# A change to a kernel

A Trainium2 kernel in raw Bass. Each change is traced through the code before it is run; then its result is given, and at the end why.

## The inputs

From the reference program:

~~~python
D_MODEL = 1024
BATCH = 1
SEQ = 512
DEPTH = 2
DEC_BATCH = 8
DEC_SEQ = 1
PAST_LEN = 1024
PAGE_SIZE = 128
ROPE_THETA = 10000.0
LN_EPS = 1e-5
NEG_INF = -1e30
ALPHA = (2 * DEPTH) ** 0.25
BETA = (8 * DEPTH) ** -0.25
N_EVEN = (DEPTH + 1) // 2
N_ODD = DEPTH // 2
WINDOW = 128
SWA_HEADS = 8
SWA_KV_HEADS = 2
SWA_HEAD_DIM = 64
SWA_GROUP = SWA_HEADS // SWA_KV_HEADS
RET_HEADS = 8
RET_DK = 64
RET_DV = 64
RET_CHUNK = 128
SWA_Q_W = SWA_HEADS * SWA_HEAD_DIM
SWA_KV_W = SWA_KV_HEADS * SWA_HEAD_DIM
RET_QK_W = RET_HEADS * RET_DK
RET_V_W = RET_HEADS * RET_DV
EVEN_SPLITS = (SWA_Q_W, SWA_KV_W, SWA_KV_W, RET_QK_W, RET_QK_W, RET_V_W, RET_V_W)
EVEN_IN_W = SWA_Q_W + 2 * SWA_KV_W + 2 * RET_QK_W + 2 * RET_V_W
EVEN_OUT_W = SWA_Q_W + RET_V_W
MLA_HEADS = 8
MLA_Q_RANK = 256
MLA_KV_RANK = 128
MLA_NOPE = 64
MLA_ROPE = 32
MLA_V = 64
MLA_IN_W = MLA_Q_RANK + MLA_KV_RANK + MLA_ROPE
MLA_ROW_W = MLA_KV_RANK + MLA_ROPE
Q_BLOCK = 128
N_MEM = 256
MEM_HEADS = 4
MOE_TOP_K = 2
~~~

The reference program's inputs, by name, type and shape:

~~~text
x_prompt: float32 [1, 512, 1024]
x_sample: float32 [8, 1, 1024]
mem_prompt: float32 [1, 256, 1024]
cache_swa_k: float32 [1, 8, 128, 2, 64]
cache_swa_v: float32 [1, 8, 128, 2, 64]
state_ret: float32 [1, 8, 8, 64, 64]
cache_mla: float32 [1, 80, 128, 160]
page_table: int32 [8, 8]
cache_mem_k: float32 [2, 8, 256, 4, 64]
cache_mem_v: float32 [2, 8, 256, 4, 64]
w_in_even: float32 [1, 1024, 2816]
swa_sink: float32 [1, 8]
ret_gn_g: float32 [1, 512]
ret_gn_b: float32 [1, 512]
w_out_even: float32 [1, 1024, 1024]
w_in_odd: float32 [1, 1024, 416]
mla_q_norm: float32 [1, 256]
mla_kv_norm: float32 [1, 128]
w_uq: float32 [1, 256, 768]
w_uk: float32 [1, 128, 8, 64]
w_uv: float32 [1, 128, 8, 64]
w_out_odd: float32 [1, 512, 1024]
w_mem_q: float32 [2, 1024, 256]
w_mem_k: float32 [2, 1024, 256]
w_mem_v: float32 [2, 1024, 256]
w_mem_o: float32 [2, 256, 1024]
moe_w_group: float32 [2, 1024, 4]
moe_b_group: float32 [2, 4]
moe_w_router: float32 [2, 1024, 16]
moe_b_router: float32 [2, 16]
moe_w_in: float32 [2, 16, 1024, 512]
moe_w_out: float32 [2, 16, 256, 1024]
ln_g: float32 [2, 3, 1024]
ln_b: float32 [2, 3, 1024]
~~~

## The kernel

This version passes the check below. Parts that the changes do not touch are left out, as marked.

~~~python
from contextlib import ExitStack
import numpy as np
import concourse.bass as bass
from concourse import mybir
F32 = mybir.dt.float32
I32 = mybir.dt.int32
U32 = mybir.dt.uint32
ALU = mybir.AluOpType
ACT = mybir.ActivationFunctionType
AX = mybir.AxisListType
P = 128
D = 1024
KD = D // P
SEQ = 512
DB = 8
T = SEQ + DB
# ... lines 17 to 27 left out
SLOTS = 5
ARENA = 20944
PIECE = 2048
EXTRA_SLOTS = 4
LATE_SLOTS = 2
ALL_SLOTS = SLOTS + EXTRA_SLOTS + LATE_SLOTS
GROUP = 32
CAP = 3 * GROUP
SPILL = 2 * T // (CAP + 1)
BLOCKS_M = NE * CAP // P
NB = BLOCKS_M + SPILL
SCATTERED = (BLOCKS_M, BLOCKS_M - 2)
PER_SPILL = ((4, 5), (9, 11))
# ... lines 41 to 47 stand in the diff
    f = np.float32
    pos = np.concatenate([np.arange(SEQ), np.full(DB, PAST)]).astype(f)
    inv64 = (f(10000.0) ** (-np.arange(0, 64, 2, dtype=f) / f(64))).astype(f)
    ang = (pos[None, :] * inv64[:, None]).astype(f)
    cos, sin = np.cos(ang).astype(f), np.sin(ang).astype(f)
    cos_f = np.tile(cos, (4, 1))
    sin_f = np.concatenate([-sin, sin, -sin, sin], 0)
    inv32 = (f(10000.0) ** (-np.arange(0, 32, 2, dtype=f) / f(32))).astype(f)
    ang2 = (pos[:, None] * inv32[None, :]).astype(f)
    c2, s2 = np.cos(ang2).astype(f), np.sin(ang2).astype(f)
    tab = np.zeros((NT * P, 64), f)
    tab[:T] = np.concatenate([c2, c2, -s2, s2], 1)
    rope_t = tab.reshape(NT, P, 64).transpose(1, 0, 2)
    q = np.arange(P)[:, None]
    s = np.arange(2 * P)[None, :]
    band = np.where((q + P - s >= 0) & (q + P - s < P), 0.0, NEG).astype(f)
    h = np.arange(8, dtype=f)
    lg = np.log1p(-np.exp2(f(-5.0) - h)).astype(f)
    by_bank = [0, 2, 4, 6, 1, 3, 5, 7]
    i = np.arange(P, dtype=f)
    diff = i[None, :] - i[:, None]
    decay = np.where(diff[:, None, :] >= 0,
                     np.exp(np.maximum(diff, 0)[:, None, :] * lg[None, :, None]), 0.0) * 0.125
    hp = (2 * np.arange(4)[None, :] + (np.arange(P) // 64)[:, None])
    qdec = np.exp((i[None, None, :] + 1) * lg[hp][:, :, None])
    kdec = np.exp((P - 1 - i)[:, None] * lg[None, :]) * 0.125
    sdec = np.exp(P * lg[hp])
# ... lines 75 to 81 stand in the diff
    token = 4 * np.arange(2)[None, :, None] + np.arange(P)[:, None, None] // 32
    small[:, OWN:OWN + 16] = np.where(token == np.arange(DB)[None, None, :], 0.0, NEG).reshape(P, 16)
    small[:8, 24:32] = vmask
    small[:, 32:36] = iota4
    small[:, 36:44] = -0.5
    small[:, IOTA:IOTA + P] = i
# ... lines 88 to 93 stand in the diff
    route[:, 0] = i[:, None] < i[None, :]
    route[:, 1] = 1.0
    before = np.arange(NE)[None, :] < np.arange(NE)[:, None]
    route[:, 2:4] = before.reshape(1, 2, P)
    return {
        "c_ident": np.eye(P, dtype=f),
        "c_cos": cos_f.astype(f), "c_sin": sin_f.astype(f),
        "c_rope": np.ascontiguousarray(rope_t, f),
        "c_band": band,
        "c_decay": np.ascontiguousarray(decay.astype(f)[:, by_bank]), "c_qdec": qdec.astype(f), "c_small": small,
        "c_route": route, "c_zeros": np.zeros((P, D), f),
# ... lines 105 to 108 left out
def sliding_steps(n):
    out = [("S", 0), ("S", 1), ("W", 0)]
    for i in range(n):
        out += [("T", i)] + ([("S", i + 2)] if i + 2 < n else []) + [("W", i + 1), ("O", i)]
    return out
def latent_steps(n):
    out = [("S", 0), ("S", 1)]
    for i in range(n):
        out += ([("S", i + 2)] if i + 2 < n else []) + [("T", i)] + ([("O", i - 1)] if i else [])
    return out + [("O", n - 1)]
SWA_WEAVE = [[("qr", 1)], [("qr", 2)], [("qr", 3)], [("kr", 0)], [("kr", 1)], [("kr", 2)], [("kr", 3)],
             [("vr", 0)], []]
SWA_SAMPLE = [("kwT",), ("vr", 1), ("swS",), ("g", 0), ("swR",), ("g", 1), ("vgs",), ("swT",), ("swO",)]
# ... lines 122 to 143 stand in the diff
    if name in ("skT", "retG", "sU", "sO", "sOt"):
        return (name, *rest)
    return (*norm_of.get(name, (name, l)), *rest)
PAGE_PE = keys("""pcT.0 pcT.1 pcT.2 pcT.3 pcT.4 pS.0 pcT.5 row.0 pcT.6 pcT.7 pS.1 row.1 pT.0 pTn.0 pT.1 pTn.1 pO.0 pO.1 pOt""")
PAGE_ACT = keys("""pcT.1 pcT.3 pcT.5 pcT.6 exp.0 exp.1 pT.0 pTn.0 pT.1 pTn.1 pO.0 pO.1""")
PAGE_DVE = keys("""pcT.0 pcT.2 pcT.4 max.0 pcT.7 scale.0 max.1 scale.1""")
# ... lines 150 to 203 left out
def decoder_step(nc, io, outs):
# ... lines 205 to 209 left out
    W = []
# ... lines 211 to 219 left out
    for i, last in enumerate(ein_last):
# ... lines 221 to 226 left out
    for l in range(DEPTH):
# ... lines 228 to 246 left out
        for e in range(NE):
            first, last = first_block(e), last_block(e)
# ... lines 249 to 260 left out
    for n, (name, src, shape, last) in enumerate(W):
# ... lines 262 to 266 left out
        before = held.setdefault(slot, [])
# ... lines 268 to 271 left out
    with ExitStack() as ctx:
        def sb(name, shape, dt=F32):
            return ctx.enter_context(nc.sbuf_tensor(name, shape, dt))
# ... lines 275 to 277 left out
        ring = sb("ring", [P, SLOTS, PIECE])
        x = sb("x", [P, NT, D])
        xT = sb("xT", [P, KD, T])
        oT = xT
        ident = sb("ident", [P, P])
        cosf = sb("cosf", [P, T])
        sinf = sb("sinf", [P, T])
        rope_t = sb("rope_t", [P, NT, 64])
# ... lines 286 to 292 stand in the diff
        slot_dest = sb("slot_dest", [P, NB], U32)
        spill = sb("spill", [1, 1 + SPILL], I32)
        lnb = sb("lnb", [P, 2, D])
        mkT = sb("mkT", [P, DEPTH, 2, 256])
        mv = sb("mv", [P, DEPTH, 2, 256])
        wr = sb("wr", [P, DEPTH, KD, 32])
        rb = sb("rb", [P, DEPTH, 20])
        ptab = sb("ptab", [1, 64], I32)
        pbuf = sb("pbuf", [P, 2, 1024])
        pT = sb("pT", [P, 2, 1024])
        rowmax = sb("rowmax", [P, 2, 4])
        negmax = sb("negmax", [P, 2, 4])
        rowsum = sb("rowsum", [P, 2, 4])
        sinke = sb("sinke", [P, 2, 4])
        sinkb = sb("sinkb", [P, 8])
        sinkr = sb("sinkr", [64, 1])
        st = sb("st", [P, 32])
# ... lines 310 to 315 left out
        at = [0]
        def part(*dims, at0=None):
            n = int(np.prod(dims))
            o = at[0] if at0 is None else at0
            if at0 is None:
                at[0] += n
                assert at[0] <= ARENA, at[0]
            v = arena[:, o:o + n]
            names = "abcde"[:len(dims)]
            if len(dims) > 1:
                v = v.rearrange("p (" + " ".join(names) + ") -> p " + " ".join(names),
                                **{c: d for c, d in zip(names, dims)})
            return v
        qaT = part(4, T)
        kaD = part(2, T)
        qrT = part(4, T)
        krT = part(4, T)
        v_tok = part(NT, 640)
        g_s = part(NT, 512)
# ... lines 335 to 343 stand in the diff
        gng = lnb[:, :, 0:512]
        mk = (part(2, 256, at0=4 * T), cosf[:, 0:512].rearrange("p (a b) -> p a b", a=2))
        Kw = part(8, P)
        Vw = part(8, P)
        early_ln = part(2, D, at0=at[0] - 16 * P)
        early_ln_end = at[0]
        ka_tok = part(P)
        ks_tok = part(512)
# ... lines 352 to 354 left out
        soT = part(4, 8)
        o_swa = (lnb[:, :, 512:1024], part(2, 512))
        o_swa_s = part(4, 8)
        qas = soT
        Ss = pT[:, :, :].rearrange("p a (b c) -> p (a b c)", b=2).rearrange("p (b j e) -> p b j e", b=8, j=4)
        mem_tok = pbuf
        memF = (part(KD, 256, at0=0), pT[:, :, :].rearrange("p a (k q) -> p (a k) q", q=256))
        at[0] = 0
# ... lines 363 to 371 left out
        at[0] = 0
# ... lines 373 to 392 left out
        ex = part(2, 256)
# ... lines 394 to 407 left out
        at[0] = 0
# ... lines 409 to 433 left out
        krp = part(16, P, at0=qn_at)
        srow = [part(1032, at0=0), part(1032, at0=qr_at - 512)]
        pTn = part(2, P, at0=1032)
        ctx_row = part(2, P, at0=1288)
        qr_rep = part(8, P, at0=768)
        pTp = pT[:, :, :].rearrange("p a (g r) -> p a g r", g=NPAGE)
# ... lines 440 to 446 stand in the diff
                 "x_out", "x_stored", "half_hidden", "q_wide_zero", "q_wide_ready", "states_out", "tokens_ready", "sq_done", "qrS_zero", "oin_ready", "qrtok_ready"]
        s = {n: sem(n) for n in names}
        pair_full = [sem(f"pair_full{i}") for i in range(4)]
# ... lines 450 to 460 left out
        def pair(key):
            return PS[:, J[key] % 4, :]
        def full(eng, key):
            n = J[key]
            eng.wait_ge(pair_full[n % 4], n // 4 + 1)
        def free(ins, key):
            ins.then_inc(pair_free[J[key] % 4], 1)
# ... lines 468 to 475 left out
        def wview(name):
# ... lines 477 to 481 left out
            elif slot < SLOTS + EXTRA_SLOTS:
                at_ = ARENA - (SLOTS + EXTRA_SLOTS - slot) * PIECE
                v = arena[:, at_:at_ + size]
            else:
                at_ = (slot - SLOTS - EXTRA_SLOTS) * PIECE
# ... lines 487 to 522 left out
        def _(sp):
# ... lines 524 to 529 left out
            def released(n):
                last = W[n][3]
                if last[0] == "moeH half":
                    sp.wait_ge(s["half_hidden"], BLOCKS_M * last[1] + last[2] + 1)
                else:
                    full(sp, last)
            def load_piece(n):
                name, src, shape, last = W[n]
# ... lines 538 to 542 left out
                elif slot >= SLOTS:
# ... lines 544 to 548 left out
                    sp.wait_ge(s["states_out"], 16 * 2 * (DB + 1))
# ... lines 550 to 576 left out
            def memory_cache(l):
# ... lines 578 to 580 left out
                else:
                    full(sp, ("sO",))
                    sp.wait_ge(s["stores_out"], 1)
                    for par in range(2):
                        for b in range(DB):
                            sp.dma_start(ret_s[0, b].rearrange("(j t) k e -> t k j e", t=2)[par],
                                         Ss[par * 64:par * 64 + 64, b, :, :]).then_inc(s["states_out"], 16)
# ... lines 588 to 591 left out
                if l == 0:
                    sp.wait_ge(s["gated_ready"], 5)
# ... lines 594 to 615 left out
        def _(pool):
# ... lines 617 to 626 left out
            def power(v):
                n_rstd[0] += 1
                pool.wait_ge(s["var_ready"], n_rstd[0])
                pool.tensor_tensor(v, v, small[0:v.shape[0], 36:36 + v.shape[1]], ALU.pow).then_inc(s["rstd_ready"], 1)
            def gains(i, t):
                if t == 0:
                    pool.wait_ge(s["ln_in"], 32 * (i + 1))
                    if i % 3 == 1:
                        pool.wait_ge(s["x_out"], 16 * NT * (i // 3 + 1))
                        pool.tensor_scalar(lnb[:, :, :], lnb[:, :, :], ALPHA, None, ALU.mult).then_inc(s["pool_step"], 1)
                        step[0] += 1
                        pool.wait_ge(s["pool_step"], step[0])
                full(pool, ("xT", i, t))
                r = ROWS[t]
                pool.tensor_tensor(x[0:r, t, :], x[0:r, t, :], lnb[0:r, 0, :], ALU.mult).then_inc(s["pool_step"], 1)
                step[0] += 1
                pool.wait_ge(s["pool_step"], step[0])
# ... lines 644 to 748 left out
            for par in range(2):
                for b in range(DB):
                    load(Ss[par * 64:par * 64 + 64, b, :, :],
                         io["state_ret"][0, b].rearrange("(j t) k e -> t k j e", t=2)[par], "state_in")
            pool.wait_ge(s["rope_done"], 14)
            pool.wait_ge(s["const_in"], 16 * 5)
            for n in range(1, 4):
                if n > 1:
                    full(pool, ("retO", n - 1))
                pool.tensor_tensor(qd, qrT[:, :, tile_cols(n)], qdec[:, :, :], ALU.mult).then_inc(s["qd_ready"], 1)
                power(st[:, 16:24])
            power(st[:, 16:24])
            pool.wait_ge(s["qd_ready"], 3)
            load(route[:, :, :], io["c_route"], "route_in")
            pool.wait_ge(s["stored"], 16 * n_stored[0])
# ... lines 764 to 771 stand in the diff
            steps = {"vm": masked_values, "g": lambda n: power(st[0:8, 16:24]), "st": tile_power, "sm": tile_power}
            for key in MEM_POOL:
                steps[key[0]](*key[1:])
                if key == ("vm", 3):
                    pool.wait_ge(s["stored"], 16 * n_stored[0])
                    pool.nop().then_inc(s["stores_out"], 1)
            for l in range(DEPTH):
                if l == 1:
# ... lines 780 to 784 left out
                    for b in range(SP_REQUESTS, DB):
# ... lines 786 to 803 left out
        def _(pe):
            def open_(key):
                n = J[key]
                if n >= 4:
                    pe.wait_ge(pair_free[n % 4], n // 4)
                return PS[:, n % 4, :]
            def close(mm, key):
                mm.then_inc(pair_full[J[key] % 4], 1)
# ... lines 812 to 820 left out
            def quarter(q):
                return {"tile_position": (0, 96)} if q == 3 else {}
# ... lines 823 to 855 left out
            def attention(kind, score, apply, order, between=None):
                steps = {**attention_steps(kind, score, apply), "W": between}
# ... lines 858 to 1004 left out
            steps = {"kwT": window_keys, "swS": window_scores, "swR": window_rows,
# ... lines 1006 to 1013 left out
            def ret_gated(n):
# ... lines 1015 to 1017 left out
                pe.wait_ge(s["gated_ready"], n + 1)
# ... lines 1019 to 1021 left out
            for n in range(4):
# ... lines 1023 to 1044 left out
                if n:
                    taken(pe, ("retU", n - 1))
                    pe.wait_ge(s["qd_ready"], n)
# ... lines 1048 to 1053 left out
                key = ("retU", n)
                o = open_(key)
                taken(pe, ("retK", n))
                for c in range(4):
                    mm = pe.matmul(o[:, c * P:c * P + P], kd[:, c * P:c * P + P], v_tok[:, n, 128 + c * P:256 + c * P],
# ... lines 1059 to 1061 left out
                    memory_steps[step[0]](*step[1:])
                if n:
                    ret_gated(n - 1)
            def sample_keys():
# ... lines 1066 to 1098 stand in the diff
                    return qmT[:, k, tile_cols(t)]
                if i or k >= 4:
                    return oT[:, k, tile_cols(t)]
                return o_swa[k // 2][:, k % 2, tile_cols(t)] if t < 4 else o_swa_s[:, k, :]
            def out_proj(i, t, pieces, last):
                taken(pe, last)
                key = ("y", i, t)
                o = open_(key)
                if t == NT - 1:
                    for n, name in enumerate(pieces):
                        landed(pe, name)
                        w = wview(name)
                        for k in range(2):
                            for q in range(4):
                                mm = pe.matmul(o[32 * q:32 * q + 8, 0:256], out_part(i, 2 * n + k, t), w[:, k, 256 * q:256 * q + 256],
                                               start=(n == 0 and k == 0), stop=(n == len(pieces) - 1 and k == 1), **quarter(q))
                    close(mm, key)
                    return
                for h in range(2):
                    for n, name in enumerate(pieces):
                        landed(pe, name)
                        w = wview(name)
                        for k in range(2):
                            mm = pe.matmul(o[0:ROWS[t], 512 * h:512 * h + 512], out_part(i, 2 * n + k, t),
# ... lines 1123 to 1129 stand in the diff
                    out_proj(3 * l, t, pieces, ("uv", 3) if l else ("retG", t))
                def queries(t):
                    key = ("mq", l, t)
                    o = open_(key)
                    taken(pe, ("xT", 3 * l, t))
                    landed(pe, ("mq", l))
                    w = wview(("mq", l))
# ... lines 1137 to 1156 left out
                def cache_keys(g):
                    key = ("kcT", l, g)
                    o = open_(key)
                    pe.wait_ge(s["kc_in"], 16 * DB * (l + 1))
# ... lines 1161 to 1191 left out
                def sample_outputs():
# ... lines 1193 to 1195 left out
                    pe.wait_ge(s["vc_in"], 16 * DB * (l + 1))
# ... lines 1197 to 1223 left out
                steps = {**retention_tail, "y": project, "x": lambda t: transpose_x(3 * l, t), "mq": queries,
                         **attention_steps(f"mem{l}", score, apply), "kc": cache_keys, "ms": lambda: sample_scores(0),
# ... lines 1226 to 1229 left out
            def experts(l):
# ... lines 1231 to 1305 left out
                steps = {"X": step_x, "H": step_h, "T": step_t, "Y": step_y}
# ... lines 1307 to 1367 left out
            def latent_attention():
# ... lines 1369 to 1393 left out
                steps = {"xT": transpose_x, "oin": oin, "oinT": oin_back, "ukT": latent_keys}
# ... lines 1395 to 1446 left out
                                       start=False, stop=True, **({"tile_position": (b, 0)} if b == 96 else {}))
# ... lines 1448 to 1462 left out
                wide = lambda r0: {"tile_position": (0, 96)} if r0 == 96 else {}
# ... lines 1464 to 1524 left out
                steps = {"pcT": page_latents, "pS": lambda i: open_(("pS", i)), "row": page_scores, "pT": page_probs,
# ... lines 1526 to 1561 left out
        def _(act):
            def copy(dst, src):
                return act.activation(dst, src, ACT.Copy)
            def take(key, dst, src):
                full(act, key)
                free(copy(dst, src(pair(key)) if callable(src) else src), key)
# ... lines 1568 to 1617 left out
            def take_projected(key):
# ... lines 1619 to 1625 left out
                elif key[0] == "g":
                    full(act, key)
                    g, o = gate_views(*key)
                    act.activation(g, o, ACT.Exp, scale=-1.0).then_inc(s["g_exp"], 1)
                else:
# ... lines 1631 to 1633 left out
                    for i in range(2):
                        g, o = gate_views("vgs", i)
                        act.activation(g, o, ACT.Exp, scale=-1.0).then_inc(s["g_exp"], 1)
# ... lines 1637 to 1697 left out
            def row_exps(dst, count, w, scale, sink):
# ... lines 1699 to 1702 left out
                act.activation(dst[0:count, 0:w], dst[0:count, 0:w], ACT.Exp, bias=st[0:count, 26:27], scale=scale,
                               accum_out=st[0:count, 28:29]).then_inc(s["row_exp"], 1)
# ... lines 1705 to 1708 left out
            for key in SWA_SAMPLE:
# ... lines 1710 to 1716 left out
                elif key == ("swT",):
                    row_exps(sRs, 64, P, 0.125, True)
                    take(key, pTs_sw, lambda o: o[:, 0:64])
                elif key == ("swO",):
                    take(key, o_swa_s, lambda o: o[:, 0:32].rearrange("p (c b) -> p c b", c=4))
            def take_gated(n):
                r = ROWS[n]
                take(("retG", n), oT[:, 4:8, tile_cols(n)], lambda o: o[:, 0:4 * r].rearrange("p (c q) -> p c q", c=4))
            for n in range(4):
                for at_ in ("K", "U"):
                    for key in RET_WEAVE.get((at_, n), []):
                        take_memory(key)
                if n:
# ... lines 1730 to 1738 stand in the diff
                    if l == 0 and t == 0:
                        act.wait_ge(s["states_out"], 16 * 2 * (DB + 1))
                    probs_turned(t)
                def queries(t):
                    r = ROWS[t]
                    take(("mq", l, t), qmT[:, :, tile_cols(t)], lambda o: o[:, 0:2 * r].rearrange("p (c q) -> p c q", c=2))
                def wide_queries():
                    taken(act, ("mq", l, 4))
                    act.wait_ge(s["q_wide_zero"], l + 1)
                    for h in range(4):
                        q = 64 * (h % 2)
                        ins = copy(q_wide[q:q + 64, h // 2, :, h], qmT[q:q + 64, h // 2, 512:520])
                    ins.then_inc(s["q_wide_ready"], 1)
                def row_exps():
                    key = ("msS", l)
                    n_rows[0] += 1
                    act.wait_ge(s["row_neg"], n_rows[0])
                    for i in range(2):
# ... lines 1757 to 1763 stand in the diff
                         "rex": row_exps,
                         "mT": lambda: take(("msT", l), pTm, lambda o: o[:, 0:512].rearrange("p (i c r) -> p i c r", i=2, c=2)),
                         "mO": lambda: take(("msO", l), qmT[:, :, 512:520], lambda o: o[:, 0:16].rearrange("p (c b) -> p c b", c=2)),
                         "lc": lambda t: take(("lg", l, t), logitT[:, tile_cols(t)], lambda o: o[:, 0:ROWS[t]])}
                for key in MEM_ACT[l]:
                    steps[key[0]](*key[1:])
            def experts(l):
# ... lines 1771 to 1791 left out
                def step_h(b):
# ... lines 1793 to 1796 left out
                    act.activation(ex[:, b % 2, :], pair(key)[:, 0:256], ACT.Exp, scale=-1.0).then_inc(s["moe_exp"], 1)
# ... lines 1798 to 1804 left out
                steps = {"X": step_x, "H": step_h, "T": lambda b: None, "Y": step_y}
# ... lines 1806 to 1810 left out
                with spilled(act, l):
# ... lines 1812 to 1815 left out
                    for j in range(SPILL):
# ... lines 1817 to 1819 left out
                        act.activation(ex[:, 0, :], PS[:, 1, 0:256], ACT.Exp, scale=-1.0).then_inc(sem_["act"], 1)
# ... lines 1821 to 1823 left out
                        act.activation(rows_at, PS[:, 2, :], ACT.Copy, scale=slot_gate[:, BLOCKS_M + j:BLOCKS_M + j + 1]).then_inc(sem_["act"], 1)
            def latent_attention():
# ... lines 1826 to 1849 left out
                steps = {"xT": turned, "oin": latent_squares, "oinT": back,
# ... lines 1851 to 1860 left out
                    take(("qrT", t), qrT2[:, :, tile_cols(t)], lambda o: o[:, 0:256].rearrange("p (c q) -> p c q", c=2))
# ... lines 1862 to 1885 left out
                steps = {"pcT": page_latents, "exp": page_exps,
# ... lines 1887 to 1909 left out
            for t in range(NT):
# ... lines 1911 to 1913 left out
                act.activation(rstd[0:r, t, 0:1], squares[0:r, t % 3:t % 3 + 1], ACT.Sqrt, scale=1.0 / D,
                               bias=small[0:r, EPSILON:EPSILON + 1]).then_inc(s["root_ready"], 1)
# ... lines 1916 to 1921 left out
        def _(dve):
            steps = [0]
            def link(ins):
                ins.then_inc(s["vec_step"], 1)
                steps[0] += 1
                dve.wait_ge(s["vec_step"], steps[0])
# ... lines 1928 to 1936 left out
            def gate(what, i):
                g, o = gate_views(what, i)
                dve.wait_ge(s["g_exp"], GATES.index((what, i)) + 1)
                link(dve.tensor_scalar(g, g, 1.0, None, ALU.add))
                link(dve.reciprocal(g, g))
                ins = dve.tensor_tensor(g, o, g, ALU.mult)
# ... lines 1943 to 1952 left out
            def attention_steps(kind):
# ... lines 1954 to 1975 left out
                def scale(i):
# ... lines 1977 to 1988 left out
            def sliding_attention(between):
                maxima, scale = attention_steps("swa")
# ... lines 1991 to 2001 left out
            def latent_blocks(between):
                maxima, scale = attention_steps("mla")
# ... lines 2004 to 2026 left out
            def memory_row_maxima(l):
# ... lines 2028 to 2030 left out
                dve.tensor_scalar(st[:, 26:28], st[:, 24:26], -SCALE["mem0"], None, ALU.mult).then_inc(s["row_neg"], 1)
# ... lines 2032 to 2057 left out
            def new_state(n):
# ... lines 2059 to 2067 left out
                dve.tensor_tensor(S[0:64, :, :], u[0:64, :, 0:64], S[0:64, :, :], ALU.add)
                free(dve.tensor_tensor(S[64:P, :, :], u[64:P, :, 64:P], S[64:P, :, :], ALU.add), key)
            def head_views(n):
                r = ROWS[n]
                flat = o_t[0:r, n % 2, :]
                return flat, flat.rearrange("p (h e) -> p h e", h=8), st[0:r, 8:16], st[0:r, 16:24]
            def centred(n):
                key = ("retO", n) if n < 4 else ("sOt",)
                r = ROWS[n]
                full(dve, key)
                if n >= 2:
                    full(dve, ("retG", n - 2))
                flat, heads, mean, var = head_views(n)
                by_bank = flat.rearrange("p (c q e) -> p q c e", c=4, q=2)
# ... lines 2082 to 2088 stand in the diff
                free(dve.tensor_tensor(by_bank, o, mean_b.unsqueeze(3).to_broadcast([r, 2, 4, 64]), ALU.subtract), key)
            def gated(n):
                r = ROWS[n]
                flat, heads, mean, var = head_views(n)
                sqr = o_u[0:r, :].rearrange("p (h e) -> p h e", h=8)
                wide = lambda a: a.unsqueeze(2).to_broadcast([r, 8, 64])
                taken(dve, ("retO", n) if n < 4 else ("sOt",))
                link(dve.tensor_tensor(sqr, heads, heads, ALU.mult))
                link(dve.tensor_reduce(var, sqr, AX.X, ALU.add))
                dve.wait_ge(s["rstd_ready"], variance(dve.tensor_scalar(var, var, 1.0 / 64, EPS, ALU.mult, ALU.add)))
# ... lines 2099 to 2101 left out
                dve.tensor_tensor(flat, flat, g_s[0:r, n, :], ALU.mult).then_inc(s["gated_ready"], 1)
# ... lines 2103 to 2114 left out
            def new_sample_state(j):
                key = ("sU", j)
                full(dve, key)
                u = pair(key).rearrange("p (b e) -> p b e", b=DB)
                for q in (0, 64):
# ... lines 2120 to 2125 stand in the diff
                o = pair(key)
                m = rms[0:r, t % 2, :]
                tab = rope_t[0:r, t, :]
                kr = rows[0:r, t, P:ROW_W]
# ... lines 2130 to 2132 left out
                dve.wait_ge(s["rstd_ready"], variance(dve.tensor_scalar(m[:, 3:4], m[:, 1:2], 1.0 / 128, EPS, ALU.mult, ALU.add)))
# ... lines 2134 to 2137 left out
                free(dve.tensor_tensor(tm[:, 16:32], o[0:r, 384:400], tab[:, 48:64], ALU.mult), key)
                taken(dve, key)
                link(dve.tensor_tensor(kr, kr, tm, ALU.add))
                dve.tensor_copy(kr4[0:r, t % 2, :].rearrange("p (a b) -> p a b", a=4),
                                kr.unsqueeze(1).to_broadcast([r, 4, 32])).then_inc(s["oin_ready"], 1)
            def residual(i, t):
# ... lines 2144 to 2151 left out
                if t == NT - 1:
                    for q in range(4):
                        xq = xt[:, 256 * q:256 * q + 256]
                        ins = dve.scalar_tensor_tensor(xq, xq, ALPHA, pair(key)[32 * q:32 * q + 8, 0:256], ALU.mult, ALU.add)
# ... lines 2156 to 2166 left out
            def normalise(t, n):
                r = ROWS[t]
                dve.wait_ge(s["rstd_ready"], n)
                dve.tensor_scalar(x[0:r, t, :], x[0:r, t, :], mv_t[0:r, t, 0:1], rstd[0:r, t, 0:1], ALU.subtract, ALU.mult).then_inc(normed[t], 1)
# ... lines 2171 to 2178 left out
            def memory_stage(l):
                maxima, scale = attention_steps(f"mem{l}")
                n_of = {}
                def sample_gated(n):
                    centred(n)
                    gated(n)
                def tile_stats(i, t):
                    residual(i, t)
                    n_of[t] = stats(x[:, t, :], t)
                def gains(t):
                    xt = x[0:ROWS[t], t, :]
                    full(dve, ("xT", 3 * l, t))
                    dve.wait_ge(normed[t], 3 * l + 1)
                    dve.wait_ge(s["ln_in"], 32 * (3 * l + 1))
# ... lines 2193 to 2199 stand in the diff
                         "xm": lambda t: to_xT(3 * l + 1, t)}
                for key in MEM_DVE[l]:
                    steps[key[0]](*key[1:])
# ... lines 2203 to 2215 left out
            def combine_latents(after):
                n_of = {}
# ... lines 2218 to 2221 left out
                def finished(t):
                    r = ROWS[t]
                    dve.wait_ge(s["rstd_ready"], n_of[t])
                    dve.tensor_scalar(x[0:r, t, :], x[0:r, t, :], centre[0:r, t % 3:t % 3 + 1], rstd[0:r, t, 0:1], ALU.add, ALU.mult
                                      ).then_inc(normed[t], 1)
                steps = {"a": lambda t: first_add(2, t), "b": lambda t: second_add(2, t), "s": spread, "n": finished,
# ... lines 2228 to 2230 left out
            def combine_last():
                def rooted(t):
                    r = ROWS[t]
                    xt = x[0:r, t, :]
                    scale, mid = rstd[0:r, t, 0:1], centre[0:r, t % 3:t % 3 + 1]
# ... lines 2236 to 2240 left out
                    dve.scalar_tensor_tensor(xt, xt, scale, lnb[0:r, 1, :], ALU.mult, ALU.add).then_inc(s["last_ready"], 1)
                def summed(t):
# ... lines 2243 to 2251 left out
                    else:
                        for q in range(4):
                            xq = xt[:, 256 * q:256 * q + 256]
                            ins = dve.scalar_tensor_tensor(xq, pair(key)[32 * q:32 * q + r, 0:256], 1.0, xq, ALU.mult, ALU.add,
# ... lines 2256 to 2273 left out
            def router(l):
# ... lines 2275 to 2362 left out
                for c in range(2):
                    ins = dve.tensor_tensor(hot_block[:, NT * c:NT * c + NT, 0, :], hot4[:, c], numbers.unsqueeze(2).to_broadcast([P, NT, NB]),
# ... lines 2365 to 2386 left out
            def experts(l):
# ... lines 2388 to 2424 left out
                with spilled(dve, l):
# ... lines 2426 to 2431 left out
                    for j in range(SPILL):
                        dve.wait_ge(sem_["act"], 3 * j + 2)
                        gated_units(PS[:, 1, :], ex[:, 0, :], gate_up[:, 0, :], link_spilled).then_inc(sem_["dve"], 1)
# ... lines 2435 to 2448 left out
            def latent_attention():
                dve.memset(qlS, 0.0)
                dve.memset(qrS, 0.0).then_inc(s["qrS_zero"], 1)
                def rotate(t):
# ... lines 2453 to 2467 left out
                    else:
                        link(dve.tensor_tensor(q, q, u, ALU.add))
                        dve.tensor_copy(qr_rep[0:8, :, :].rearrange("p h (a e) -> p h a e", a=4),
                                        q.unsqueeze(2).to_broadcast([8, 8, 4, 32])).then_inc(s["qrtok_ready"], 1)
                def take(key, dst, src):
                    full(dve, key)
                    free(dve.tensor_copy(dst, src), key)
# ... lines 2475 to 2481 left out
                def gains(i):
                    if i == GAIN_BLOCKS:
                        dve.wait_ge(s["ln_in"], 32 * 3)
                    if i >= GAIN_BLOCKS:
                        t, c = divmod(i - GAIN_BLOCKS, 2)
                        xt = x[0:ROWS[t], t, :]
                        ins = dve.tensor_tensor(xt, xt, lnb[0:ROWS[t], c, :], (ALU.mult, ALU.add)[c])
# ... lines 2489 to 2495 left out
                for i in range(2):
                    own = small[:, OWN + 8 * i:OWN + 8 * i + 8]
                    ins = dve.tensor_tensor(srow[i][:, 1024:1032], pair(key)[:, 512 * i:512 * i + 8], own, ALU.add)
                free(ins, key)
                taken(dve, key)
                def page_maxima(i):
# ... lines 2502 to 2506 left out
                    dve.tensor_scalar(st[:, 26:27], st[:, 24:25], -SCALE["mla"], None, ALU.mult).then_inc(s["row_neg"], 1)
                def page_scale(i):
# ... lines 2509 to 2511 left out
                    dve.tensor_scalar(srow[i], srow[i], st[:, 30:31], None, ALU.mult).then_inc(s["row_probs"], 1)
# ... lines 2513 to 2569 left out
~~~

## The check

Each version is built for the chip and then run in the instruction-level simulator with its race detector on. The run must end, and the outputs must be finite and agree with the reference within bounds. A version can fail by a data race, a semaphore race, a deadlock, NaN or inf, wrong values, a read of memory that it has not written, or a refusal by the build. The simulator fills memory that was never written with NaN and refuses most reads of bytes that still belong to an earlier tile.

## Change 1, to the kernel above

~~~diff
--- before.py
+++ after.py
@@ -41,7 +41,7 @@
 SHARE = 4
 NOWHERE = 2048
 STEPS = (T - 1) // CAP
-LIMITS, TOKENS, FILLED, EPSILON, IOTA, OWN, SELECT = 44, 52, 57, 58, 60, 192, 208
+LIMITS, TOKENS, FILLED, EPSILON, IOTA, OWN, SELECT, HEAD_CHUNK, SAMPLE_OF = 44, 52, 57, 58, 60, 192, 208, 228, 232
 def tile_cols(t):
     return slice(t * P, t * P + ROWS[t])
 def shape_constants():
@@ -75,7 +75,7 @@
     sdec1 = np.exp(lg[hp])
     vmask = np.eye(8)
     iota4 = np.tile(np.arange(4) - 8.0, (P, 1))
-    small = np.zeros((P, 228), f)
+    small = np.zeros((P, 264), f)
     small[:, 0:8] = kdec
     small[:, 8:12] = sdec
     small[:, 12:16] = sdec1
@@ -88,6 +88,11 @@
     small[:, LIMITS:LIMITS + STEPS] = CAP * np.arange(1, STEPS + 1)
     small[:DB, FILLED] = 1.0
     small[:, EPSILON] = EPS
+    row, head = np.arange(P) // 32, np.arange(P) % 32
+    small[:, HEAD_CHUNK:HEAD_CHUNK + 4] = (head[:, None] // 2 == np.arange(4)[None, :])
+    for n in range(4):
+        own = (4 * (n // 2) + row[:, None] == np.arange(8)[None, :]) & (head[:, None] % 2 == n % 2) & (head[:, None] < 8)
+        small[:, SAMPLE_OF + 8 * n:SAMPLE_OF + 8 * n + 8] = own
     small[:, SELECT:SELECT + 20] = np.arange(P)[:, None] % 32 == np.arange(20)[None, :]
     small[:, TOKENS:TOKENS + NT] = i[:, None] + P * np.arange(NT)[None, :]
     route = np.zeros((P, 4, P), f)
@@ -122,22 +127,22 @@
 RET_WEAVE = {("K", 0): [("memF", 0, 0), ("memF", 0, 1)], ("K", 1): [("mkv", 0, 0)], ("K", 2): [("mkv", 0, 1)], ("K", 3): [("mkT", 0)]}
 def keys(text):
     return [tuple(int(w) if w.isdigit() else w for w in word.split(".")) for word in text.split()]
-MEM_PE = [keys("""y.0 skT y.1 sU.0 sU.1 sU.2 y.2 sU.3 retG.3 x.0 x.1 sO x.2 sOt y.3 retG.4 mq.0 mq.1 S.0 x.3 mq.2 S.1 T.0 S.2
+MEM_PE = [keys("""y.0 skT y.1 sU.0 sU.1 y.2 sU.2 sU.3 retG.3 x.0 x.1 sO x.2 sOt y.3 retG.4 mq.0 mq.1 S.0 x.3 mq.2 S.1 T.0 S.2
                   mq.3 O.0 T.1 S.3 T.2 y.4 kc.0 O.1 T.3 kc.1 O.2 mo.0 x.4 mo.1 mq.4 mo.2 ms kc.2 kc.3 O.3 ms2 mo.3 mT xm.0 mO
                   xm.1 mo.4 xm.2 lg.0 lg.1 xm.3 xm.4 lg.2 lg.3 lg.4 rt"""),
           keys("""y.0 y.1 x.0 y.2 x.1 y.3 x.2 y.4 mq.0 mq.1 x.3 S.0 S.1 mq.2 mq.3 T.0 S.2 O.0 T.1 mo.0 T.2 x.4 O.1 O.2 mq.4 S.3
                   mo.1 mo.2 kc.0 kc.1 T.3 O.3 ms kc.2 kc.3 ms2 mo.3 mT xm.0 xm.1 xm.2 mO mo.4 xm.3 lg.0 lg.1 lg.2 xm.4 lg.3 lg.4
                   rt""")]
-MEM_DVE = [keys("""st.0 n.0 st.1 su.0 su.1 n.1 su.2 st.2 su.3 xa.0 n.2 xa.1 ga.1 xa.2 qz g.4 ga.2 ga.0 st.3 n.3 mx.0 ga.3 sc.0
+MEM_DVE = [keys("""st.0 n.0 st.1 su.0 su.1 n.1 su.2 st.2 su.3 xa.0 n.2 xa.1 so ga.1 xa.2 qz g.4 ga.2 ga.0 st.3 n.3 mx.0 ga.3 sc.0
                    xa.3 mx.1 mx.2 sc.1 sc.2 mx.3 sc.3 st.4 n.4 xa.4 sm.0 sm.1 sm.2 nm.0 nm.2 rm ga.4 nm.1 rsc sm.3 xm.0 nm.3 xm.1
                    sm.4 xm.2 nm.4 xm.3 xm.4"""),
            keys("""qz st.0 n.0 st.1 xa.0 n.1 ga.0 st.2 xa.1 n.2 ga.1 st.3 st.4 n.3 xa.2 n.4 ga.2 xa.3 mx.0 mx.1 ga.3 sc.0 sc.1
                    mx.2 sc.2 sm.0 xa.4 ga.4 nm.0 mx.3 sm.1 sc.3 sm.2 nm.1 nm.2 rm rsc sm.3 xm.1 nm.3 xm.0 xm.2 sm.4 xm.3 nm.4 xm.4""")]
-MEM_ACT = [keys("""kst tg.3 xa.0 xa.1 so xa.2 tg.4 qm.0 qm.1 ex.0 qm.2 xa.3 tc.0 ex.1 ex.2 qm.3 oc.0 tc.1 ex.3 tc.2 kc.0 oc.1 tc.3
+MEM_ACT = [keys("""kst qs tg.3 xa.0 xa.1 xa.2 tg.4 qm.0 qm.1 ex.0 qm.2 xa.3 tc.0 ex.1 ex.2 qm.3 oc.0 tc.1 ex.3 tc.2 kc.0 oc.1 tc.3
                    kc.1 oc.2 xa.4 qm.4 qw kc.2 kc.3 oc.3 rex mT xm.0 mO xm.1 lc.0 lc.1 xm.2 xm.3 xm.4 lc.2 lc.3 lc.4"""),
            keys("""xa.0 xa.1 qm.0 xa.2 qm.1 xa.3 ex.0 ex.1 qm.2 qm.3 tc.0 oc.0 ex.2 tc.1 tc.2 xa.4 oc.1 oc.2 qm.4 qw ex.3 kc.0
                    kc.1 tc.3 kc.2 kc.3 oc.3 rex mT xm.1 xm.0 mO xm.2 lc.0 lc.1 xm.3 lc.2 xm.4 lc.3 lc.4""")]
-MEM_POOL = keys("""vm.0 vm.1 st.0 vm.2 st.1 vm.3 st.2 g.4 st.3 st.4 sm.0 sm.1 sm.2 sm.3 sm.4""")
+MEM_POOL = keys("""vm.0 vm.1 vm.2 vm.3 st.0 st.1 st.2 g.4 st.3 st.4 sm.0 sm.1 sm.2 sm.3 sm.4""")
 def memory_job(l, name, *rest):
     norm_of = {"y": ("y", 3 * l), "x": ("xT", 3 * l), "mo": ("y", 3 * l + 1), "xm": ("xT", 3 * l + 1), "kc": ("kcT", l), "ms": ("msS", l),
                "S": ("memS", l), "T": ("memT", l), "O": ("memO", l), "mT": ("msT", l), "mO": ("msO", l)}
@@ -286,7 +291,7 @@
         band = sb("band", [P, 256])
         decay = sb("decay", [P, 8, P])
         qdec = sb("qdec", [P, 4, P])
-        small = sb("small", [P, 228])
+        small = sb("small", [P, 264])
         lnc = sb("lnc", [P, 3 * DEPTH, 2, KD])
         route = qdec
         block_tokens = sb("block_tokens", [P, NB], U32)
@@ -335,9 +340,11 @@
         swap0 = at[0]
         swapb = part(2, T)
         retP = part(8, P, at0=swap0)
-        vmk = [part(8, P, at0=swap0), part(8, P, at0=at[0])]
+        vmk = part(8, P, at0=swap0)
         kd = part(512)
         qd = part(4, P)
+        q_state = qd.rearrange("p a b -> p (a b)")[:, 0:DB * GROUP].rearrange("p (b n) -> p b n", b=DB)
+        o_state = kd.rearrange("p (i c e) -> p i c e", i=2, c=4)
         S = part(4, 64)
         o_t = part(2, 512)
         o_u = part(512)
@@ -440,7 +447,7 @@
         names = ["mem_loaded", "const_in", "ident_in", "router_in", "sink_in", "gn_in", "cache_in",
                  "state_in", "newk_in", "kc_in", "vc_in", "odd_in", "ptab_in", "pages_in", "late_pages_in", "ln_in", "stored",
                  "var_ready", "rstd_ready", "x_ready", "last_ready", "swapped", "rope_done", "negmax_ready", "probs_ready",
-                 "vec_step", "pool_step", "g_exp", "qd_ready", "vm_ready", "gated_ready",
+                 "vec_step", "pool_step", "g_exp", "qd_ready", "vm_ready", "q_state_zero", "q_state_ready", "gated_ready",
                  "row_neg", "row_exp", "row_probs", "router_neg", "router_exp", "moe_exp",
                  "moe_done", "picks_ready", "places_ready", "route_in", "rope_in", "sum_ready", "squares_ready", "lnc_in", "cleared", "held_ready", "root_ready",
                  "wr_zero", "stores_out", "rows_out",
@@ -764,8 +771,14 @@
             load_ln(0, early_ln)
             memory_out(0)
             def masked_values(j):
-                full(pool, ("sU", j - 2) if j >= 2 else ("retU", 3))
-                pool.tensor_tensor(vmk[j % 2][0:8, :, :], v_tok[0:8, 4, 128 + j * P:256 + j * P].unsqueeze(1).to_broadcast([8, 8, P]),
+                if j == 0:
+                    full(pool, ("retO", 3))
+                    full(pool, ("retU", 3))
+                    pool.memset(q_state, 0.0).then_inc(s["q_state_zero"], 1)
+                    pool.wait_ge(s["q_state_zero"], 1)
+                else:
+                    pool.wait_ge(s["vm_ready"], j)
+                pool.tensor_tensor(vmk[32 * j:32 * j + 8, :, :], v_tok[0:8, 4, 128 + j * P:256 + j * P].unsqueeze(1).to_broadcast([8, 8, P]),
                                    small[0:8, 24:32].unsqueeze(2).to_broadcast([8, 8, P]), ALU.mult).then_inc(s["vm_ready"], 1)
             def tile_power(t):
                 power(rstd[0:ROWS[t], t, 0:1])
@@ -1066,33 +1079,40 @@
                 key = ("skT",)
                 o = open_(key)
                 for c in range(4):
-                    mm = pe.transpose(o[0:8, c * P:c * P + P], krT[:, c, 512:520], ident[:, :])
+                    mm = pe.matmul(o[32 * c:32 * c + 8, 0:P], krT[:, c, 512:520], ident[:, :], start=True, stop=True, **quarter(c))
                 close(mm, key)
-            def state_update(j):
-                key = ("sU", j)
-                o = open_(key)
+            def state_updates(j):
+                if j % 2 == 0:
+                    return
+                pairs = [(i, open_(("sU", i))) for i in (j - 1, j)]
                 taken(pe, ("skT",))
                 pe.wait_ge(s["vm_ready"], j + 1)
                 for h in range(2):
-                    mm = pe.matmul(o[:, 512 * h:512 * h + 512], ks_tok[0:8, j * P:j * P + P],
-                                   vmk[j % 2][0:8, 4 * h:4 * h + 4, :], start=True, stop=True)
-                close(mm, key)
+                    last = []
+                    for i, o in pairs:
+                        rows_ = slice(32 * i, 32 * i + 8)
+                        last.append(pe.matmul(o[:, 512 * h:512 * h + 512], ks_tok[rows_, 0:P], vmk[rows_, 4 * h:4 * h + 4, :], start=True, stop=True,
+                                              **({"tile_position": (96, 0)} if i == 3 else {})))
+                for (i, o), mm in zip(pairs, last):
+                    close(mm, ("sU", i))
             def state_output():
                 key = ("sO",)
                 o = open_(key)
                 taken(pe, ("sU", 3))
-                for b in range(DB):
-                    for h in range(8):
-                        q, c = 64 * (h % 2), h // 2
-                        mm = pe.matmul(o[q:q + 64, c * 8 + b:c * 8 + b + 1], Ss[q:q + 64, b, c, :],
-                                       qrT[q:q + 64, c, 512 + b:513 + b], start=True, stop=True)
+                pe.wait_ge(s["q_state_ready"], 1)
+                for i in range(2):
+                    for q in range(4):
+                        mm = pe.matmul(o[32 * q:32 * q + 32, 512 * i:512 * i + 256], q_state[:, 4 * i + q, :], Ss[:, 4 * i + q, :, :],
+                                       start=True, stop=True, **quarter(q))
                 close(mm, key)
             def state_output_back():
                 key = ("sOt",)
                 o = open_(key)
                 taken(pe, ("sO",))
-                for c in range(4):
-                    mm = pe.transpose(o[0:8, c * P:c * P + P], soT[:, c, :], ident[:, :])
+                for par in range(2):
+                    for i in range(2):
+                        at_ = SAMPLE_OF + 8 * (2 * i + par)
+                        mm = pe.matmul(o[0:8, 256 * par:256 * par + 256], small[:, at_:at_ + 8], o_state[:, i, :, :], start=(i == 0), stop=(i == 1))
                 close(mm, key)
             def out_part(i, k, t):
                 if i % 3 == 1:
@@ -1123,7 +1143,7 @@
                                            w[:, k, 512 * h:512 * h + 512], start=(n == 0 and k == 0),
                                            stop=(n == len(pieces) - 1 and k == 1))
                 close(mm, key)
-            retention_tail = {"skT": sample_keys, "retG": ret_gated, "sU": state_update, "sO": state_output, "sOt": state_output_back}
+            retention_tail = {"skT": sample_keys, "retG": ret_gated, "sU": state_updates, "sO": state_output, "sOt": state_output_back}
             def memory_stage(l):
                 pieces = [("out", l, i) for i in range(2 if l else 4)]
                 def project(t):
@@ -1730,9 +1750,15 @@
                     take_gated(n - 1)
             def sample_keys():
                 full(act, ("skT",))
-                free(act.activation(ks_tok[0:8, :], pair(("skT",))[0:8, 0:512], ACT.Copy, scale=0.125), ("skT",))
-            def state_outputs():
-                take(("sO",), soT, lambda o: o[:, 0:32].rearrange("p (c b) -> p c b", c=4))
+                for c in range(4):
+                    ins = act.activation(ks_tok[32 * c:32 * c + 8, 0:P], pair(("skT",))[32 * c:32 * c + 8, 0:P], ACT.Copy, scale=0.125)
+                free(ins, ("skT",))
+            def state_queries():
+                act.wait_ge(s["q_state_zero"], 1)
+                for par in range(2):
+                    rows_ = slice(64 * par, 64 * par + 64)
+                    ins = copy(q_state[rows_, :, par:8:2], qrT[rows_, :, 512:520].rearrange("p c b -> p b c"))
+                ins.then_inc(s["q_state_ready"], 1)
             def memory_stage(l):
                 exps, probs_turned, outputs = attention_steps(f"mem{l}")
                 def turned(t):
@@ -1757,7 +1783,7 @@
                         ins = act.activation(sRm[:, i, :], pair(key)[:, 512 * i:512 * i + 256], ACT.Exp, bias=st[:, 26 + i:27 + i],
                                              scale=0.125, accum_out=st[:, 28 + i:29 + i])
                     free(ins, key)
-                steps = {"kst": sample_keys, "tg": take_gated, "so": state_outputs,
+                steps = {"kst": sample_keys, "tg": take_gated, "qs": state_queries,
                          "xa": lambda t: take_xT(3 * l, range(t, t + 1)), "xm": lambda t: take_xT(3 * l + 1, range(t, t + 1)),
                          "qm": queries, "ex": exps, "tc": turned, "oc": outputs, "qw": wide_queries,
                          "kc": lambda g: take(("kcT", l, g), KcT[:, g % 2, :, :, :], lambda o: o.rearrange("p (a b c) -> p a b c", a=2, b=2)),
@@ -2082,7 +2108,7 @@
                 if n < 4:
                     o = pair(key)[0:r, :].rearrange("p (q n) -> p q n", q=2)[:, :, 0:256].rearrange("p q (c e) -> p q c e", c=4)
                 else:
-                    o = pair(key)[0:r, 0:512].rearrange("p (c q e) -> p q c e", c=4, q=2)
+                    o = pair(key)[0:r, 0:512].rearrange("p (q c e) -> p q c e", c=4, q=2)
                 mean_b = mean.rearrange("p (c q) -> p q c", q=2)
                 link(dve.tensor_reduce(mean_b, o, AX.X, ALU.add))
                 link(dve.tensor_scalar(mean, mean, 1.0 / 64, None, ALU.mult))
@@ -2120,6 +2146,11 @@
                     ins = dve.scalar_tensor_tensor(Ss[q:q + 64, :, j, :], Ss[q:q + 64, :, j, :], small[q:q + 64, 12 + j:13 + j],
                                                    u[q:q + 64, :, q:q + 64], ALU.mult, ALU.add)
                 free(ins, key)
+            def own_chunks():
+                key = ("sO",)
+                full(dve, key)
+                free(dve.tensor_tensor(o_state, pair(key).rearrange("p (i n) -> p i n", i=2)[:, :, 0:256].rearrange("p i (c e) -> p i c e", c=4),
+                                       small[:, HEAD_CHUNK:HEAD_CHUNK + 4].unsqueeze(1).unsqueeze(3).to_broadcast([P, 2, 4, 64]), ALU.mult), key)
             def latent_rows(t):
                 key = ("oin", t)
                 r = ROWS[t]
@@ -2193,7 +2224,7 @@
                     rows_of = lnb if l else early_ln
                     link(dve.tensor_tensor(xt, xt, rows_of[0:ROWS[t], 0, :], ALU.mult))
                     link(dve.tensor_tensor(xt, xt, rows_of[0:ROWS[t], 1, :], ALU.add))
-                steps = {"su": new_sample_state, "g": sample_gated, "st": lambda t: tile_stats(3 * l, t), "n": lambda t: normalise(t, n_of[t]),
+                steps = {"su": new_sample_state, "so": own_chunks, "g": sample_gated, "st": lambda t: tile_stats(3 * l, t), "n": lambda t: normalise(t, n_of[t]),
                          "xa": lambda t: to_xT(3 * l, t), "mx": maxima, "sc": scale, "qz": lambda: wide_queries(l),
                          "rm": lambda: memory_row_maxima(l), "rsc": lambda: memory_row_scale(l),
                          "ga": gains, "sm": lambda t: tile_stats(3 * l + 1, t), "nm": lambda t: normalise(t, n_of[t]),
~~~

### Trace

1. Hunks in order.
- Constants: HEAD_CHUNK=228, SAMPLE_OF=232; `small` widens to 264 on host and in SBUF.
- MEM_PE: y.2 moves before sU.2. MEM_DVE gains `so`; MEM_ACT swaps `so` for `qs`; MEM_POOL runs vm.0..3 first.
- `vmk` becomes one buffer at swap0, split by partitions; `q_state` aliases `qd`; `o_state` aliases `kd`.
- New semaphores `q_state_zero`, `q_state_ready`.
- Pool `masked_values`: new waits, memset, output at partitions 32j.
- PE: `sample_keys` as column-tiled matmuls; `state_updates` paired on row tiles; `state_output` 8 matmuls; `state_output_back` selection matmuls.
- ACT: four `ks_tok` copies; `state_queries` replaces `state_outputs`.
- DVE: `centred(4)` layout (q c e); `own_chunks`.

2. Constants. SELECT ends at 208+20=228; HEAD_CHUNK takes 228..231; SAMPLE_OF takes 232..263. Width 264 holds them with no overlap. HEAD_CHUNK row p is 1 at c=(p%32)//2; rows with p%32≥8 are all 0. SAMPLE_OF block n=2i+par selects sample 4i+p//32 and heads of parity par below 8. `at_ = SAMPLE_OF + 8 * (2 * i + par)` matches that numbering.

3. Arena. The old second `vmk` used `at0=at[0]` and advanced nothing, so the layout is unchanged. `q_state` is 8×32=256 of qd's 512 columns; `o_state` is 2×4×64=512, all of kd.

4. Memset over `qd`: can it hit a live reader or writer? Pool writes of `qd` are followed by `pool.wait_ge(s["qd_ready"], 3)` before the MEM_POOL loop. PE reads `qd` after `pe.wait_ge(s["qd_ready"], n)`; the passing code frees it for rewriting with `full(pool, ("retO", n - 1))`, and the new `full(pool, ("retO", 3))` is that wait for the last chunk. The matmuls themselves are left out. `full(pool, ("retU", 3))` is retained for swap0.

5. `vmk` writes. j=0 follows `pool.wait_ge(s["q_state_zero"], 1)`; j=1,2,3 wait `vm_ready` ≥1,2,3. Only Pool increments it, one at a time, so each value has one meaning. Outputs lie at partitions 0..7, 32..39, 64..71, 96..103: disjoint, so the dropped wait on ("sU", j−2) protected a reuse that no longer exists. Both inputs start at partition 0. For j≥1 the output starts in another quadrant than the inputs; the Trainium skill, GPSIMD Engine Reference, ties core k to partitions 16k..16k+15 for ordinary compute, and does not say whether the build refuses a shifted output. The check it names elsewhere compares only input start partitions. This stays an open risk of refusal.

6. `sample_keys`. Stationary `krT[:, c, 512:520]` is 128×8, moving `ident` 128 columns, output partitions 32c..32c+7, columns 0..127, one bank, four different quadrants; c=3 carries tile (0,96) through `quarter`, as `out_proj` does. Result is krT transposed. ACT copies partition-aligned into `ks_tok[32c:32c+8, 0:P]`; the four writes are disjoint, and `free` sits on the last.

7. `state_updates`, PSUM slots. With skT at index k mod 4: y.1 k+1, sU.0 k+2, sU.1 k+3, y.2 k, sU.2 k+1, sU.3 k+2, retG.3 k+3, x.0 k, x.1 k+1, sO k+2, x.2 k+3, sOt k. At j=1 both pairs open: sU.0 and sU.1 wait on a retention-loop job and on y.0 (k−1≡k+3), released by DVE st.0, which precedes su.0. At j=3: sU.2 needs y.1 freed (st.1), sU.3 needs sU.0 freed (su.0); y.2 needs skT freed (ACT kst). DVE order st.0 n.0 st.1 su.0 su.1 n.1 su.2 st.2 su.3: su.2 needs PE past y.2, which needs only kst and retG.2. No cycle.

8. Row tiles and banks. Matmul order is (h0,i0),(h0,i1),(h1,i0),(h1,i1); the two row tiles go to different pairs, hence different banks, which satisfies the rule in the Trainium skill, PSUM, that different row tiles must not share a bank at once. `last` is reset per h, so it holds the h=1 matmuls, each closing its own pair once. Operands `ks_tok[rows_]` and `vmk[rows_]` share start partition 32i; i=3 names (96,0). `vm_ready` ≥ j+1 = 2, then 4, covers both writes. Values equal the old chunk j product.

9. Pool reorder against `n_rstd`. Pool waits at vm.0 only for retO.3 and retU.3, issued by PE before the memory stage; the powers st.0, st.1, st.2, g.4 keep their order. DVE n.0 waits for Pool st.0, which now follows vm.3; vm.0..3 depend on nothing later in DVE.

10. `state_queries`. `q_state[rows_, :, par:8:2]` is [64,8,4]; the source rearranged "p b c" is [64,8,4]. Head 2c+par lands in column 2c+par on its 64 partitions; everything else is zero from the memset, ordered by `act.wait_ge(s["q_state_zero"], 1)`. Is the DVE rope write of `qrT` ordered before this ACT read? Pool waited `rope_done` ≥14 before the memset, whose increment ACT waits on; the same wait guards Pool's own read of `qrT`. The two copies are disjoint in partitions and the increment is on the second; the passing `wide_queries` has that form, and the ACT queue is strict FIFO.

11. `state_output`. Stationary `q_state[:, b, :]` 128×32, moving `Ss[:, b]` 256 columns; output quadrant q, bank i, columns 0..255. Row h, column (c,e) is q_h·S[c]; `taken(pe, ("sU", 3))` orders the DVE updates of Ss, all issued by su.3. SP's `full(sp, ("sO",))` still fires once.

12. `own_chunks` writes `kd`: last PE reader is retU.3, an earlier matmul than sO's closing one, and DVE waits `full(dve, key)`; matmuls complete in program order (Trainium skill, TensorE). The writer of kd precedes via `taken(pe, ("retK", n))`. PSUM columns read, 0..255 and 512..767, on all 128 partitions, were all written in step 11. One PSUM input only. Position: `so` follows xa.1, and sO needs su.3 freed and `qs`; x.2 needs retG.3 freed (ACT tg.3); sOt needs x.0 freed and `so`. No cycle.

13. `state_output_back`. Bank 0, quadrant 0: par 0 start, accumulate; par 1 start at columns 256..511, accumulate. The second start clears bits after group 0 has finished, leaving data intact. Column par·256+c·64+e of row b sums the single nonzero row (b, head 2c+par). `centred(4)` reads "(q c e)", giving [r,2,4,64], matching `by_bank` and `mean_b`. PE's read of `small` is new; DVE read `small` in `own_chunks` before the free that `taken(pe, ("sO",))` awaits, and Pool's `const_in` wait precedes `vm_ready`.

14. Removed waits. ACT `so` carried `full(act, ("sO",))`; ACT's later overwrite of pT is guarded by `states_out`, which SP raises only after `full(sp, ("sO",))`. ACT's xa.0/xa.1 precede as before. Later writes over `qrT` (such as `Kc`, layout left out) come after sO on PE: SP waits for `full(sp, ("sO",))` before it loads `Kc`.

15. Weighing. No race, cycle or value error appears in the printed lines. The open doubt is a build refusal of the Pool output shifted by quadrant (step 5). The riskiest new access is the memset and ACT fill of `q_state` over `qd`, closed by `full(pool, ("retO", 3))` and `act.wait_ge(s["q_state_zero"], 1)`. The version is expected to pass.

Verdict before the run: it passes the check (chance of passing: 77 in 100).

### Result

The version failed with a data race.

~~~text
RaceCondition: Serialization hazard (Pool instruction with Q7 core 0 writing SBUF partitions 96-111 then Pool instruction with Q7 core 6 writing SBUF partitions 96-111): the earlier instruction is Pool instruction #94 and engine Pool is only synchronized with Pool instructions through #93 when the current instruction issues; two Q7 cores both reading, or both writing, the same 16 SBUF partitions at the same time can corrupt data and hang the Pool engine (seen on trn2 hardware). Make the Pool engine wait for the earlier instruction's completion before it issues the current one.
Earlier instruction:
I-1920 :  PL TensorTensor wait:S[vm_ready]>=3 out=[dt.float32@arena_set+2023664:[[20944, 8], [1, 1024]]] in=[dt.float32@arena_set+10352:[[20944, 8], [0, 8], [1, 128]], dt.float32@small_set+24:[[264, 8], [1, 8], [0, 128]]] op=AluOpType.mult  update:S[vm_ready]++1
Current instruction:
I-1924 :  PL TensorTensor wait:S[var_ready]>=5 out=[dt.float32@rstd_set:[[5, 128], [1, 1]]] in=[dt.float32@rstd_set:[[5, 128], [1, 1]], dt.float32@small_set+36:[[264, 128], [1, 1]]] op=AluOpType.pow  update:S[rstd_ready]++1
~~~

## Trying a fix

The earlier instruction is `masked_values(3)`: its wait is `vm_ready` >= 3, and 2023664 = 96 * 20944 + 13040, so its 8 rows start at partition 96. Counted from the operand's start, core 0 writes them. The current instruction is `power` on `rstd`: four powers stand in the retention code, so `var_ready` >= 5 is `st.0`. Its 128 rows start at 0, and core 6 writes partitions 96-111. The output `vmk[32 * j:32 * j + 8, :, :]` introduced the shifted core. Each later `vm` waits for the one before it, but nothing waits for #94: `var_ready` is raised by DVE, hence "only through #93". Pool must see `vm_ready` at 4 before `st.0`. The existing `("vm", 3)` branch in the loop is the point just after the last shifted write. No other printed Pool instruction needs the wait.

~~~diff
--- before.py
+++ after.py
@@ -787,4 +787,5 @@
                 steps[key[0]](*key[1:])
                 if key == ("vm", 3):
+                    pool.wait_ge(s["vm_ready"], 4)
                     pool.wait_ge(s["stored"], 16 * n_stored[0])
                     pool.nop().then_inc(s["stores_out"], 1)
~~~

Only the four `masked_values` calls raise `vm_ready`, each by 1, so a count of 4 means that #94 has completed before `st.0` issues. The earlier `vmk` writes already have waits at 1, 2 and 3. The new wait depends only on Pool work already issued, so it adds no cycle. The remaining risk is a second fault after `st.0`, above all a left-out later writer over `kd` or `qd`, which now live until `sOt` and `sO`. Chance of passing: 77 in 100.

The patched version passed the check.

The run confirms that Pool's wait for `vm_ready` at 4 ends the reported hazard, and it showed none of the later faults feared over `kd` and `qd`; the patched version was not run on a chip. It cures the fault, gives up only the overlap of `vm.3` with Pool's next steps and keeps the whole change. "nothing waits for #94" is true of Pool only: `state_updates(3)` on PE waits for `vm_ready` >= 4.

## Why change 1 failed

The deciding rule comes from the message: two Q7 cores must not both read, or both write, the same 16 SBUF partitions at once, even in different tensors. The Trainium skill, GPSIMD Engine Reference, agrees that consecutive Pool instructions are no barrier between cores. Before the change `vmk[j % 2][0:8]` kept each product inside core 0's own slice. On trn2 the hazard has been seen to corrupt data and hang the engine; whether the cores meet depends on timing.

The trace in hindsight. Step 5 saw that "the output starts in another quadrant than the inputs" and turned it only into "an open risk of refusal"; the build accepted it. The step listed the waits before j=1,2,3, closed on "disjoint" bytes, and never asked what orders `vm.3` against the next Pool instruction. Its tie of core k to partitions 16k..16k+15 does not hold for an operand that starts elsewhere than at partition 0, since the cores are counted from the operand's start partition.

Step 9 named that neighbour, "Pool st.0, which now follows vm.3", but tested it only for deadlock.

The printed code showed the gap: the highest Pool wait on `vm_ready` is 3 while four increments are issued, and `MEM_POOL` puts a 128-partition `power` directly after the last shifted write.

Step 15's statement of no race is therefore false. It also took the `q_state` overlay on `qd` for the riskiest new access, while the run failed at the last `vmk` write.

To carry over. When a change moves the start partition of a Pool operand, or puts Pool instructions with different start partitions near each other, count the Q7 cores from each operand's start. Where different cores of two Pool instructions would both read, or both write, the same 16 SBUF partitions, even in different tensors, check that Pool has waited for the earlier instruction's completion, directly or through other waits, before it issues the later one. A wait placed at the head of each trip leaves the last trip uncovered.
